# A change to a kernel

A Trainium2 kernel in raw Bass. Each change is traced through the code before it is run; then its result is given, and at the end why.

## The inputs

From the reference program:

~~~python
D_MODEL = 1024
BATCH = 1
SEQ = 1024
DEPTH = 1
MEM_LEN = 256
LN_EPS = 1e-5
DN_ALPHA = (2.0 * DEPTH) ** 0.25
DN_BETA = (8.0 * DEPTH) ** -0.25
DIL_GROUPS = ((128, 1), (512, 4), (2048, 16))
N_DIL_GROUPS = 3
DIL_HEADS = 4
DIL_HEAD_DIM = 128
DIL_WIDTH = DIL_HEADS * DIL_HEAD_DIM
DIL_GROUP_COLS = N_DIL_GROUPS * DIL_HEADS * DIL_HEAD_DIM
DIL_QKV_COLS = 3 * DIL_GROUP_COLS
DIL_BLOCK = 128
REL_BUCKETS = 32
REL_MAX_DIST = 2048
HG_HEADS = 4
HG_DK = 128
HG_DV = 128
HG_WIDTH = HG_HEADS * HG_DV
HG_COLS = 4 * HG_WIDTH
HG_I_OFF = DIL_QKV_COLS + HG_WIDTH
HG_CHUNK = 64
MEM_HEADS = 4
MEM_HEAD_DIM = 128
MEM_WIDTH = MEM_HEADS * MEM_HEAD_DIM
N_BRANCHES = 3
GATE_COLS = N_BRANCHES * D_MODEL
IN_COLS = DIL_QKV_COLS + HG_COLS + MEM_WIDTH + GATE_COLS
IN_SPLITS = (DIL_QKV_COLS, DIL_QKV_COLS + HG_COLS, DIL_QKV_COLS + HG_COLS + MEM_WIDTH)
PEER_HEADS = 8
PEER_N_KEYS = 128
PEER_N_EXPERTS = PEER_N_KEYS * PEER_N_KEYS
PEER_DHALF = 128
PEER_DKEY = 2 * PEER_DHALF
def setup_inputs(seed: int = 0) -> dict:
    key = jax.random.key(seed)
    ks = jax.random.split(key, 18)
    f32 = jnp.float32
    def nrm(k, shape, scale):
        return jax.random.normal(k, shape, f32) * scale
    col_scale = np.ones((IN_COLS,), np.float32)
    col_scale[2 * DIL_GROUP_COLS:3 * DIL_GROUP_COLS] = DN_BETA
    col_scale[HG_I_OFF:HG_I_OFF + HG_WIDTH] = DN_BETA
    mem_scale = np.concatenate([np.ones((MEM_WIDTH,)), np.full((MEM_WIDTH,), DN_BETA)]).astype(np.float32)
    d_inv = D_MODEL ** -0.5
    return {
        'x': nrm(ks[0], (BATCH, SEQ, D_MODEL), 1.0),
        'mem': nrm(ks[1], (BATCH, MEM_LEN, D_MODEL), 1.0),
        'w_in': nrm(ks[2], (DEPTH, D_MODEL, IN_COLS), d_inv) * jnp.asarray(col_scale),
        'b_gate': nrm(ks[3], (DEPTH, GATE_COLS), 0.1),
        'w_mem_kv': nrm(ks[4], (DEPTH, D_MODEL, 2 * MEM_WIDTH), d_inv) * jnp.asarray(mem_scale),
        'rel_bias': nrm(ks[5], (REL_BUCKETS, N_DIL_GROUPS * DIL_HEADS), 0.3),
        'hgrn_lb': nrm(ks[6], (DEPTH + 1, HG_HEADS * HG_DK), 0.1),
        'hgrn_norm_w': 1.0 + nrm(ks[7], (DEPTH, HG_WIDTH), 0.05),
        'w_branch': nrm(ks[8], (DEPTH, N_BRANCHES, DIL_WIDTH, D_MODEL), DIL_WIDTH ** -0.5 * DN_BETA),
        'w_out': nrm(ks[9], (DEPTH, D_MODEL, D_MODEL), d_inv * DN_BETA),
        'ln1_g': 1.0 + nrm(ks[10], (DEPTH, D_MODEL), 0.05),
        'ln1_b': nrm(ks[11], (DEPTH, D_MODEL), 0.02),
        'w_peer_q': nrm(ks[12], (DEPTH, D_MODEL, PEER_HEADS * PEER_DKEY), d_inv),
        'peer_sub_keys': nrm(ks[13], (DEPTH, PEER_HEADS, 2, PEER_N_KEYS, PEER_DHALF), PEER_DHALF ** -0.5),
        'peer_u': nrm(ks[14], (DEPTH, PEER_N_EXPERTS, D_MODEL), d_inv),
        'peer_v': nrm(ks[15], (DEPTH, PEER_N_EXPERTS, D_MODEL), DN_BETA),
        'ln2_g': 1.0 + nrm(ks[16], (DEPTH, D_MODEL), 0.05),
        'ln2_b': nrm(ks[17], (DEPTH, D_MODEL), 0.02),
    }
def setup_inputs(seed=0):
    import zlib
    import numpy as np
    out = dict(_drawn_inputs(seed))
    spreads = {}
    factors = {'b_gate': 3.343, 'rel_bias': 3.58, 'hgrn_norm_w': 3.003, 'ln2_b': 2.881}
    for name, (base, spread) in spreads.items():
        noise = np.random.default_rng([zlib.crc32(name.encode()), seed]).standard_normal(out[name].shape)
        drawn = base * np.exp(spread * noise) if base else spread * noise
        out[name] = __import__('jax').numpy.asarray(drawn.astype(out[name].dtype))
    for name, factor in factors.items():
        out[name] = (out[name] * factor).astype(out[name].dtype)
    return out
~~~

## The kernel

This version passes the check below. Parts that the changes do not touch are left out, as marked.

~~~python
import math
from contextlib import ExitStack
import numpy as np
import concourse.bass as bass
from concourse import mybir
F32 = mybir.dt.float32
F32R = mybir.dt.float32r
U32 = mybir.dt.uint32
ALU = mybir.AluOpType
ACT = mybir.ActivationFunctionType
AX = mybir.AxisListType.X
P = 128
S = 1024
D = 1024
KD = D // P
HALF = 512
NHALF = S // HALF
NB = HALF // P
NH = 4
# ... lines 20 to 22 left out
CH = 64
NCH = HALF // CH
PH = 8
# ... lines 26 to 37 left out
TOK = 4
# ... lines 39 to 47 left out
E_ROWS = 4
E_GROUPS = SLOTS // E_ROWS
E_MID, E_OUT, E_PQ = 8, 8, 8
G_OUT = E_MID * (D // P) // E_ROWS
G_PQ = G_OUT + E_OUT * (D // P // 2) // E_ROWS
C_Q, C_K, C_V = 0, G * NH * P, 2 * G * NH * P
C_HG = 3 * G * NH * P
C_MQ = C_HG + 4 * NH * P
C_GATE = C_MQ + NH * P
HEAD_TILES = [("f", C_HG), ("i", C_HG + 512), ("hq", C_HG + 1024), ("g", C_HG + 1536), ("mq", C_MQ)]
for _g in range(G):
# ... lines 59 to 64 stand in the diff
NT = T_PQ + 2 * PH
LATER = NT // 2 - T_MID // 2
def bucket_constants():
    exact = BUCKETS // 2
    onehot = np.zeros((BUCKETS, G, 384), np.float32)
    mask = np.zeros((NH, G, 384), np.float32)
    for g, dil in enumerate(DIL):
# ... lines 72 to 79 left out
def shape_constants():
    onehot, mask = bucket_constants()
    s, c = np.arange(P)[:, None], np.arange(P)[None, :]
    causal = ((s <= c) & (s // CH == c // CH)).astype(np.uint32)
    resets = (np.arange(HALF) % CH != 0).astype(np.float32)
    return {
# ... lines 86 to 88 left out
        "c_causal": np.tile(causal, (1, NB)),
# ... lines 90 to 94 left out
class Steps:
    def __init__(self, sem, names, seed=1):
        self.sem = sem
        self.seed = seed
        self.names = names
        self.n = len(names)
        self.at = {name: i + 1 for i, name in enumerate(names)}
        assert len(self.at) == self.n, "two steps of one name"
        self.emitted = 0
    def after(self, name, it):
        return (it + self.seed) * self.n + self.at[name]
    def mark(self, name):
        assert self.names[self.emitted % self.n] == name, (self.names[self.emitted % self.n], name)
        self.emitted += 1
        return self.sem, 1
# ... lines 110 to 114 left out
        self.before = {}
# ... lines 116 to 123 left out
DVE_HEAD = """fa key gm scan d1 inat qe ke d2 kl scm qa vt0 s0 s1 s2 s3 s4 s5 s6 s7 s8
# ... lines 125 to 127 left out
ACT_HEAD = """f i hq sg mq ln e1 e1n k0 e2 e3 kln q0 vn0 k1 x0_0 x0_1 x0_2 x0_3 ln0 xm_0 xm_1 xm_2 xm_3
# ... lines 129 to 143 left out
def layer(nc, A):
    x_d, out_d = A["x"], A["out"]
    w_in = A["w_in"].rearrange("l (k p) c -> p (l k) c", p=P)
    w_br = A["w_branch"].rearrange("l b (k p) c -> p (l b) k c", p=P)
    w_out = A["w_out"].rearrange("l (k p) c -> p (l k) c", p=P)
    w_pq = A["w_peer_q"].rearrange("l (k p) c -> p (l k) c", p=P)
# ... lines 150 to 167 left out
    with ctx:
        def sem(name):
            return ctx.enter_context(nc.semaphore(name))
        base = (nc.sbuf_base + 31) // 32 * 32
        top = [base, base]
        where = {}
        def at(name, shape, dt=F32, offset=None):
            size = (int(np.prod(shape[1:])) * 4 + 31) // 32 * 32
            if offset is None:
                offset = top[0]
# ... lines 178 to 188 left out
        causal = at("causal", [P, HALF], U32)
        resets = at("resets", [P, HALF])
        cols = at("cols", [P, 36])
        lbc = at("lbc", [P, 32])
        zero1 = at("zero1", [P, 1])
        state = at("state", [P, NH, P])
        km = at("km", [P, NH, MEM])
        vm = at("vm", [P, 2, NH * P])
        w_raw = [at(f"w_raw{i}", [P, KD, P]) for i in range(2)]
        w_hi = [at(f"w_hi{i}", [P, KD, P], F32R) for i in range(2)]
        w_lo = [at(f"w_lo{i}", [P, KD, P], F32R) for i in range(2)]
        x_hi = at("x_hi", [P, KD, HALF], F32R)
        x_lo = at("x_lo", [P, KD, HALF], F32R)
# ... lines 202 to 230 left out
        r_side = top[0]
# ... lines 232 to 238 left out
        o_hi = at("o_hi", [P, 3 * NH, HALF], F32R, offset=r_head)
        o_lo = at("o_lo", [P, 3 * NH, HALF], F32R)
        m_hi = at("m_hi", [P, KD, HALF], F32R)
        m_lo = at("m_lo", [P, KD, HALF], F32R)
        sgate = at("sgate", [P, 3, HALF])
        assert top[0] <= r_side
        macc = at("macc", [P, 2, HALF], offset=r_br)
# ... lines 246 to 248 left out
        r_top = top[0]
# ... lines 250 to 284 left out
        sk_n = at("sk_n", [P, 2 * PH, P])
        sk_t = at("sk_t", [P, 2 * PH, P])
        mem_n = at("mem_n", [P, 2, D])
        mem_t = at("mem_t", [P, KD, MEM])
        wkv = at("wkv", [P, KD, HALF])
        wvv = over("wvv", "x_hi", [P, KD, HALF])
        x_n = [at("x_n0", [P, NB, D], offset=r_side), at("x_n1", [P, NB, D], offset=r_top)]
        table = at("table", [P, ROWS, P], offset=r_c)
        u_ring = at("u_ring", [P, U_ROWS, D])
        score_in = at("score_in", [P, 2, 4, P])
        v_ring = at("v_ring", [P, V_TILES, D])
        h1 = at("h1", [P, D])
        res2 = at("res2", [P, D])
        g2 = at("g2", [P, D])
        b2 = at("b2", [P, D])
# ... lines 300 to 304 left out
        bst2 = at("bst2", [P, 2, 6])
        bmv2 = at("bmv2", [P, 4])
        assert top[0] <= where["coefe"]
# ... lines 308 to 313 stand in the diff
        def late_topk_tiles(free):
            def lay(name, buf, skip, shape, dt=F32):
                return nc.alloc_sbuf_tensor_at(name + "_own", list(shape), dt, offset=where[buf] + skip)
# ... lines 317 to 333 left out
            t.gsm = lay("gsm", "hot2_1", 1792, [P, 2, PH])
            t.gex = nc.alloc_sbuf_tensor_at("gex_own", [P, PH, TOPK], F32, offset=free)
            t.gout = nc.alloc_sbuf_tensor_at("gout_own", [P, SLOTS], F32, offset=free)
            t.first_head = [0] * 4
            return t
        assert where["hot1_1"] == where["hot1_0"] + 2 * D and where["bmv2"] + 32 + 4 * SLOTS <= where["coefe"]
        tk_tiles.append(late_topk_tiles(where["bmv2"] + 32))
        ps = [ctx.enter_context(nc.psum_tensor(f"ps{i}", [P, HALF], F32)) for i in range(6)]
# ... lines 342 to 345 left out
        const_in = sem("const_in")
        setup_in, kv_in = sem("setup_in"), sem("kv_in")
        bias_out = sem("bias_out")
# ... lines 349 to 354 stand in the diff
        hi_in = [sem(f"hi_in{i}") for i in range(2)]
        lo_in = [sem(f"lo_in{i}") for i in range(2)]
        hi_used = [sem(f"hi_used{i}") for i in range(2)]
        xn_in = sem("xn_in")
        stage = sem("stage")
        waited = sem("waited")
        PE = Steps(sem("pe_head"), PE_HEAD)
        V = Steps(sem("dve_head"), DVE_HEAD)
        AC = Steps(sem("act_head"), ACT_HEAD)
# ... lines 364 to 370 stand in the diff
        OA = Steps(sem("out_act"), "c0 c1".split())
        OV = Steps(sem("out_dve"), "r0 r1".split())
        res_in = sem("res_in")
        LV = Steps(sem("ln_dve"), [f"st{tb}" for tb in range(NB)] + [f"ag{tb}" for tb in range(NB)] + ["ep", "mg0", "rc", "sb0"]
                   + [f"{n}{tb}" for tb in range(1, NB) for n in ("mg", "sb")])
        LA = Steps(sem("ln_act"), ["sq"])
        h1_out = sem("h1_out")
        XP = Steps(sem("xt_pe"), [f"t{k}" for k in range(KD)])
        XA = Steps(sem("xt_act"), [f"hi{k}" for k in range(KD)])
        XV = Steps(sem("xt_dve"), [f"lo{k}" for k in range(KD)])
        QP = Steps(sem("pq_pe"), "Q0 Q1".split())
        QA = Steps(sem("pq_act"), "c0 c1".split())
        TP = Steps(sem("topk_pe"), [f"s{q}" for q in range(4)])
        TA = Steps(sem("topk_act"), ["ex"])
        TK = Steps(sem("topk_dve"), [f"{n}{q}" for q in range(4) for n in
                   "max at rest max2 at2 indf cand cmax cat crest cmax2 cat2 pos1_ pos2_ posf eq in got idx gsub".split()]
                   + "gsum grec gate".split())
# ... lines 388 to 393 left out
        e_in = [sem(f"e_in{s}") for s in range(E_ROWS)]
# ... lines 395 to 412 left out
        FA = Steps(sem("fin_act"), ["sq"], seed=0)
        FV = Steps(sem("fin_dve"), "st ag ep mg rc sb".split(), seed=0)
        p_out = sem("p_out")
        block = ctx.enter_context(nc.Block())
        def psum_by_residue(t, dil):
            return t.rearrange("p (j r) -> p r j", r=dil)
        def grouped(t, dil):
# ... lines 420 to 425 stand in the diff
            return dots_before(n, k) % U_ROWS
        def turn_item(n):
            return (NSUB + 1) * n
# ... lines 429 to 456 left out
        def cross(eng, n):
            eng.drain().then_inc(stage, 1)
            eng.wait_ge(stage, 3 * n)
# ... lines 460 to 463 left out
        def boundary(hf, k):
            return 2 + 6 * hf + k
        @block.sync
        def _(sp):
# ... lines 468 to 478 left out
            sp.dma_start(causal[:, :], A["c_causal"]).then_inc(const_in, 16)
# ... lines 480 to 492 left out
            with nc.allow_non_contiguous_dma(reason="rows of a diagonal-constant block"):
                for g in range(2):
                    for h in range(NH):
                        src = bass.AP(tensor=bias_skew.tensor, offset=(g * NH + h) * P * 384 + P - 1, ap=[[383, P], [1, 2 * P]])
                        sp.dma_start(tab[:, g * NH + h, :], src).then_inc(setup_dma, 16)
                        n += 1
                for h in range(NH):
                    for u in range(4):
                        src = bass.AP(tensor=bias_skew.tensor, offset=(2 * NH + h) * P * 384 + 31, ap=[[383, 32], [32, 2], [1, 32]])
                        dst = tab[32 * u:32 * u + 32, 2 * NH + h, :].rearrange("p (t k) -> p t k", t=2)[:, :, 32 * u:32 * u + 32]
                        sp.dma_start(dst, src).then_inc(setup_dma, 16)
# ... lines 504 to 512 left out
            assert SETUP_DMAS == 16 * n + 48
            sp.wait_ge(setup_dma, SETUP_DMAS)
            def save(n):
                sp.wait_ge(w_split[n % 2], 2 * (n // 2) + 4)
# ... lines 517 to 526 stand in the diff
                apart(sp)
                sp.dma_start(w_hi[b][:, :, :].bitcast(F32), hi).then_inc(hi_in[b], 16)
                sp.wait_ge(w_used[b], NT // 2 + m + 1)
                apart(sp)
                sp.dma_start(w_lo[b][:, :, :].bitcast(F32), lo).then_inc(lo_in[b], 16)
            def stored(n):
                return [t[bass.ds(n, 1)].rearrange("a p k c -> (a p) k c") for t in (wh_d, wl_d)]
# ... lines 534 to 539 left out
            def load_queries(hf, tb, q):
# ... lines 541 to 543 left out
                sp.dma_start(tk_tiles[hf].qs[q % 2][:, :, :],
                             qp_d[hf, 4 * q:4 * q + 4, :, bass.ds(P * tb, P)].rearrange("a p t -> p a t")).then_inc(qs_in[q % 2], 16)
            def load_topk():
                sp.dma_start(tk_tiles[0].skt[:, :, :], subkeys_t).then_inc(tk_in, 16)
                sp.dma_start(tk_tiles[0].iota[:, :], A["c_iota"]).then_inc(tk_in, 16)
                for t in range(2):
                    sp.wait_ge(qp_out[t], 16 * PH + 16)
            def edges(hf, h, it, g):
                sp.wait_ge(PE.sem, PE.after(f"pv{g}", it - 1))
                apart(sp)
                sp.wait_ge(V.sem, V.after(("l0b", "l1b", "l2b")[g], it - 1))
                apart(sp)
                if g == 0:
                    sp.dma_start(bias[:, 0, :], bias_tabs[1, bass.ds(h, 1)].rearrange("a p k -> (a p) k")).then_inc(edge_in[g], 16)
                sp.dma_start(bias[:, g + 1, :], bias_tabs[hf, bass.ds(g * NH + h, 1)].rearrange("a p k -> (a p) k")).then_inc(edge_in[g], 16)
                if hf == 1:
                    c = HALF - P if g == 0 else 0
                    sp.dma_start(kp[g][:, :], kspill[g, bass.ds(h, 1), :, c:HALF].rearrange("a p k -> (a p) k")).then_inc(edge_in[g], 16)
                    sp.dma_start(vp[g][:, :], vspill[g, bass.ds(h, 1), :, c:HALF].rearrange("a p k -> (a p) k")).then_inc(edge_in[g], 16)
            def load_ln(hf):
                sp.wait_ge(stage, 3 * boundary(hf, 2))
# ... lines 565 to 585 stand in the diff
                    for t, (name, c0) in enumerate(HEAD_TILES):
                        n = NT_HEAD * h + t
                        if name[0] == "k":
                            edges(0, h, h, int(name[1]))
                        if n >= 2:
                            save(n - 2)
# ... lines 592 to 606 stand in the diff
                            load_queries(0, h, (0, 1, 4, 7).index(t))
# ... lines 608 to 624 stand in the diff
                else:
                    second_half()
                sp.wait_ge(stage, 3 * boundary(hf, 3))
                sp.dma_start(h1_d[NB * hf:NB * hf + NB].rearrange("b p d -> p b d"), res[:, :, :]).then_inc(h1_out, 16)
# ... lines 629 to 631 left out
                else:
                    sp.wait_ge(stage, 3 * boundary(1, 4))
# ... lines 634 to 650 left out
            for p in range(NBLK + 1):
                for i in range(NTILE):
# ... lines 653 to 658 left out
                    if i == PICK_TILE + HALF_T and p + 3 < NBLK:
# ... lines 660 to 663 left out
                        if p == 1:
                            sp.dma_start(g2[:, :], A["ln2_g"].to_broadcast([P, D])).then_inc(par_in, 16)
                            sp.dma_start(b2[:, :], A["ln2_b"].to_broadcast([P, D])).then_inc(par_in, 16)
# ... lines 667 to 677 left out
            sp.wait_ge(p_out, 16 * NBLK)
        @block.gpsimd
        def _(pool):
            for b in range(2):
# ... lines 682 to 690 stand in the diff
                pool.wait_ge(w_used[b], m + 1)
                apart(pool)
# ... lines 693 to 699 stand in the diff
                    pool.wait_ge(e_dots, E_ROWS * g + s + 1)
                    if s == 0:
                        pool.wait_ge(e_blk, 48)
                        pool.tensor_copy(icole[:, r, :], pidxe[:, bass.ds(slot + k, E_ROWS)]).then_inc(e_idx, 1)
                        pool.wait_ge(e_idx, g + 1)
                    apart(pool)
                    pool.indirect_dma_start(out=e_ring[:, s, :], out_offset=None, in_=u_tab,
                                            in_offset=bass.IndirectOffsetOnAxis(ap=icole[:, r, s:s + 1], axis=0)).then_inc(e_in[s], 16)
            with pool.Fori(0, NH) as h:
                for t in range(NT_HEAD):
                    split_hi_lo(t % 2, NT_HEAD // 2 * h + t // 2)
            for hf in range(NHALF):
# ... lines 712 to 728 stand in the diff
            for n in range(1, NBLK):
                pool.wait_ge(pk_in[n % 2], 32 * (n // 2) + 32)
                for k in range(SLOTS):
                    pool.wait_ge(u_dots, dots_before(n, k) + 1)
                    pool.indirect_dma_start(
                        out=u_ring[:, slot_of(n, k), :], out_offset=None, in_=u_tab,
                        in_offset=bass.IndirectOffsetOnAxis(ap=pidx[n % 2][:, k:k + 1], axis=0)).then_inc(u_in[slot_of(n, k)], 16)
        @block.tensor
        def _(pe):
            pe.sem_inc(PE.sem, PE.n)
            for st in (MP, OP, XP, QP, TP):
# ... lines 740 to 777 left out
            def tile(n, hi, lo, k_n, out, ready=False):
                b, m = n
                if ready:
                    pe.wait_ge(hi_in[b], 16 * (m - NT // 2) + 16)
                else:
                    pe.wait_ge(w_split[b], 2 * (m - hf * (T_MID // 2)) + 3)
                for k in range(k_n):
                    first = pe.matmul(out, w_hi[b][:, k, :], hi[:, k, :], start=(k == 0), stop=False)
                    if k == 0:
                        first.then_inc(w_used[1 - b], 1)
                    pe.matmul(out, w_hi[b][:, k, :], lo[:, k, :], start=False, stop=False)
                if ready:
                    pe.wait_ge(lo_in[b], 16 * (m - NT // 2) + 16)
                else:
                    pe.wait_ge(w_split[b], 2 * (m - hf * (T_MID // 2)) + 4)
                for k in range(k_n):
                    last = pe.matmul(out, w_lo[b][:, k, :], hi[:, k, :], start=False, stop=(k == k_n - 1))
                    if ready and k == 0:
                        last.then_inc(hi_used[b], 1)
                return last
# ... lines 798 to 811 left out
            def transposed_half(src, it):
                for k in range(KD):
                    if k >= 4:
                        pe.wait_ge(XV.sem, XV.after(f"lo{k - 4}", it))
                    transposes(ps[turn_bank(k, it)], [src[:, tb, P * k:P * k + P] for tb in range(NB)]).then_inc(*XP.mark(f"t{k}"))
# ... lines 817 to 824 left out
            for hf in range(NHALF):
                t0 = hf * NT // 2
# ... lines 827 to 829 left out
                with pe.Fori(0, NH) as h:
# ... lines 831 to 840 left out
                    def project(t):
                        name, _ = HEAD_TILES[t]
# ... lines 843 to 973 left out
                    values(1, 0)
                    a("pn2")
                    prob_t(1, "2", 0)
# ... lines 977 to 998 stand in the diff
                        last.then_inc(e_raised, 1)
                with pe.Fori(1, KD) as j:
                    for t in range(NT_MID):
                        gated(j, t)
                cross(pe, boundary(hf, 2))
                with pe.Fori(0, KD // 2) as e:
                    it = KD // 2 * hf + e
                    for t in range(2):
                        pe.wait_ge(OA.sem, OA.after(f"c{t}", it - 1))
                        tile((t, t0 + T_OUT // 2 + e), m_hi, m_lo, KD, ps[t][:, :]).then_inc(*OP.mark(f"O{t}"))
# ... lines 1009 to 1013 left out
                cross(pe, boundary(hf, 3))
                with pe.Fori(0, PH // 2) as e2:
                    for e, t in ((2 * e2 + u, t) for u in range(2) for t in range(2)):
                        it = PH * hf + e
                        pe.wait_ge(QA.sem, QA.after(f"c{t}", it - 1))
                        tile((t, t0 + T_PQ // 2 + e), x_hi, x_lo, KD, ps[t][:, :]).then_inc(*QP.mark(f"Q{t}"))
                cross(pe, boundary(hf, 4))
                if hf == 0:
                    cross(pe, boundary(hf, 5))
# ... lines 1023 to 1110 left out
        def _(act):
            act.sem_inc(AC.sem, AC.n)
# ... lines 1113 to 1119 left out
            act.activation(cols[:, :], ps[0][:, 0:36], ACT.Copy).then_inc(setup_act, 1)
# ... lines 1121 to 1124 left out
            for q in range(4):
                act.wait_ge(setup_pe, 5 + q)
                act.activation(sk_t[:, 4 * q:4 * q + 4, :].rearrange("p a n -> p (a n)"), ps[4 + q % 2][:, :], ACT.Copy).then_inc(setup_act, 1)
            for q in range(4):
                act.wait_ge(setup_pe, 9 + q)
                act.activation(mem_t[:, 2 * q:2 * q + 2, :].rearrange("p a m -> p (a m)"), ps[6 + q % 2][:, :], ACT.Copy).then_inc(setup_act, 1)
            act.wait_ge(setup_pe, 13)
            for j in range(2):
                act.activation(km[:, 2 * j:2 * j + 2, :].rearrange("p a m -> p (a m)"), ps[j][:, :], ACT.Copy).then_inc(setup_act, 1)
            act.wait_ge(setup_pe, 14)
            for m in range(2):
                act.activation(vm[:, m, :], ps[2 + m][:, :], ACT.Copy).then_inc(setup_act, 1)
            cross(act, 1)
            def split_hi(it):
# ... lines 1139 to 1150 stand in the diff
            def store_topk(hf, tb):
                it = NB * hf + tb
                act.wait_ge(TK.sem, TK.after("gate", it))
                apart(act)
                act.dma_start(idx_d[bass.ds(it, 1)].rearrange("a p k -> (a p) k"), tk_tiles[hf].idxu[:, :]).then_inc(tk_out, 16)
                act.dma_start(gate_d[bass.ds(it, 1)].rearrange("a p k -> (a p) k"), tk_tiles[hf].gout[:, :]).then_inc(tk_out, 16)
# ... lines 1157 to 1159 left out
            for hf in range(NHALF):
                t0 = hf * NT // 2
                split_hi(2 * hf)
                cross(act, boundary(hf, 0))
                with act.Fori(0, NH) as h:
# ... lines 1165 to 1167 left out
                    def v(name, back=0):
                        act.wait_ge(V.sem, V.after(name, it - back))
                    def me(name):
                        act.wait_ge(AC.sem, AC.after(name, it))
                    def copy(step, out, in_, func=ACT.Copy, **kw):
                        return act.activation(out, in_, func, **kw).then_inc(*AC.mark(step))
# ... lines 1174 to 1180 left out
                    def exps(g, i, source, tag):
                        for b in range(NB):
                            act.activation(prob[i][:, b, :], source(b), ACT.Exp, bias=stat[:, g, 0, b:b + 1],
                                           scale=(SCALE if tag == "m" else 1.0), accum_out=stat[:, g, 1, b:b + 1]).then_inc(*AC.mark(f"x{tag}_{b}"))
                    def normalise(g, tag, i):
# ... lines 1186 to 1188 left out
                        last.then_inc(*AC.mark("pn" + tag))
# ... lines 1190 to 1197 left out
                    def spill(g):
                        if hf == 0:
                            me(f"vn{g}")
                            act.dma_start(kspill[g, bass.ds(h, 1)].rearrange("a p k -> (a p) k"), k_t[:, g, :]).then_inc(spilled[g], 16)
                            act.dma_start(vspill[g, bass.ds(h, 1)].rearrange("a p k -> (a p) k"), v_n[:, g, :]).then_inc(spilled[g], 16)
# ... lines 1203 to 1311 left out
                    me("er1")
                    copy("er2", msum[:, :], msum[:, :], ACT.Exp, scale=-1.0)
                    if hf == 1:
                        store_topk(0, h)
# ... lines 1316 to 1337 stand in the diff
                        act.activation(mixt[:, t, :], ps[t][:, :], ACT.Copy).then_inc(*OA.mark(f"c{t}"))
                act.wait_ge(LV.sem, LV.after("ep", hf))
                act.activation(bmv[:, :, 3:4], bmv[:, :, 2:3], ACT.Sqrt).then_inc(*LA.mark("sq"))
                split_hi(2 * hf + 1)
                cross(act, boundary(hf, 3))
                def query(e, t):
                    it = PH * hf + e
                    act.wait_ge(QP.sem, QP.after(f"Q{t}", it))
                    act.wait_ge(qp_out[t], 16 * it + 16)
                    act.activation(qst[t][:, :], ps[t][:, :], ACT.Copy).then_inc(*QA.mark(f"c{t}"))
# ... lines 1348 to 1360 stand in the diff
                    e_gelus()
                cross(act, boundary(hf, 4))
                if hf == 0:
                    cross(act, boundary(hf, 5))
            def turn_out(n):
# ... lines 1366 to 1368 left out
                act.activation(by_slot[:, :, :].rearrange("p a t -> p (a t)"), build_bank(turn_item(n))[:, 0:3 * P], ACT.Copy).then_inc(build_out, 1)
            def scale(n, sub):
                t0 = TOK * sub
                act.wait_ge(hot_one, NSUB * n + sub + 1)
                for m in range(TOK):
                    last = act.activation(hot1[sub % 2][:, m, :], hot1[sub % 2][:, m, :], ACT.Copy, scale=by_slot[:, 2, t0 + m:t0 + m + 1])
                last.then_inc(hot_scaled, 1)
            def pair_out(n, sub):
                t0, r0 = TOK * sub, first_row(n)
                near = min(P, ROWS - r0)
                src = build_bank(pair_item(n, sub))[:, :].rearrange("p (t i) -> p t i", i=P)
                act.wait_ge(paired, NSUB * n + sub + 1)
                if n == 0 and sub == 0:
                    for t in range(2):
                        act.wait_ge(qp_out[t], 16 * PH * NHALF + 16)
                last = act.activation(table[:, r0:r0 + near, t0:t0 + TOK].rearrange("p i t -> p t i"), src[:, :, 0:near], ACT.Copy)
# ... lines 1385 to 1399 left out
            def high_parts(p, i):
# ... lines 1401 to 1409 left out
                act.activation(split_v[m % 2][0][:, :], v_ring[:, j % V_TILES, :], ACT.Copy).then_inc(high_made, 1)
# ... lines 1411 to 1442 left out
        def _(dve):
            dve.sem_inc(V.sem, V.n)
# ... lines 1445 to 1448 left out
            dve.sem_inc(e_dots, E_ROWS)
# ... lines 1450 to 1487 left out
                def mark(name):
                    return TK.mark(f"{name}{q}")
# ... lines 1490 to 1589 left out
            for hf in range(NHALF):
# ... lines 1591 to 1601 left out
                with dve.Fori(0, NH) as h:
# ... lines 1603 to 1676 left out
                    for c in range(NCH):
# ... lines 1678 to 1681 left out
                        dve.scalar_tensor_tensor(out=out, in0=chain[:, c, :], scalar=he3[:, CH * c + CH - 1:CH * c + CH],
                                                 in1=job(f"u{c % 2}")[:, P * (c // 2):P * (c // 2) + P], op0=ALU.mult, op1=ALU.add).then_inc(*V.mark(f"s{c + 1}"))
# ... lines 1684 to 1693 left out
                    for j in range(2):
                        p(f"qm{'ab'[j]}")
                        dve.tensor_reduce(out=stat[:, 3, 3, 2 * j:2 * j + 2], in_=pairs(f"qm{'ab'[j]}"), axis=AX, op=ALU.max).then_inc(*V.mark(f"mxm{'ab'[j]}"))
                    me("mxmb")
                    dve.tensor_scalar(out=stat[:, 3, 0, :], in0=stat[:, 3, 3, :], scalar1=-SCALE, scalar2=None, op0=ALU.mult).then_inc(*V.mark("nmm"))
# ... lines 1699 to 1704 left out
                    dve.scalar_tensor_tensor(out=ht[:, :], in0=job("ho")[:, :], scalar=cols[:, head_col(32)], in1=hg[:, :],
                                             op0=ALU.mult, op1=ALU.mult).then_inc(*V.mark("ho1"))
# ... lines 1707 to 1716 left out
                    dve.tensor_copy(ptc[1][:, :], job("p0c")[:, :]).then_inc(*V.mark("c0c"))
# ... lines 1718 to 1720 left out
                    dve.tensor_copy(ptc[0][:, :], job("pmc")[:, :]).then_inc(*V.mark("cmc"))
# ... lines 1722 to 1732 left out
                    dve.tensor_copy(ptc[0][:, :], job("p1c")[:, :]).then_inc(*V.mark("c1c"))
# ... lines 1734 to 1737 left out
                    dve.tensor_copy(ptc[1][:, :], job("p2c")[:, :]).then_inc(*V.mark("c2c"))
# ... lines 1739 to 1750 left out
                    tt("ew", og[:, :, :], og[:, :, :], lseb[:, :, :], ALU.mult)
# ... lines 1752 to 1757 left out
                    tt("eo", branch[:, head_col(0), :].rearrange("p a t -> p (a t)"), og[:, 0, :], msum[:, :], ALU.mult)
                cross(dve, boundary(hf, 1))
                for b in range(3):
                    part = slice(NH * b, NH * b + NH)
                    dve.tensor_copy(o_hi[:, part, :], branch[:, part, :]).then_inc(o_split, 1)
                    dve.wait_ge(o_split, 6 * hf + 2 * b + 1)
                    dve.tensor_tensor(out=o_lo[:, part, :], in0=branch[:, part, :], in1=o_hi[:, part, :].bitcast(F32), op=ALU.subtract).then_inc(o_split, 1)
                dve.wait_ge(o_split, 6 * hf + 6)
                apart(dve)
                with dve.Fori(0, KD) as j:
                    it = KD * hf + j
                    def m(name):
                        dve.wait_ge(MV.sem, MV.after(name, it))
                    for b in range(3):
                        if hf == 1:
                            e_rows(2 * b, 2 * b + 2, E_MID // E_ROWS * j, E_MID * j)
                        dve.wait_ge(MA.sem, MA.after(f"s{b}", it))
# ... lines 1775 to 1781 stand in the diff
                            m(f"a{b}")
                    if hf == 1:
                        e_rows(6, 8, E_MID // E_ROWS * j, E_MID * j)
                    mh = m_hi[:, bass.ds(j, 1), :].rearrange("p a t -> p (a t)")
                    ml = m_lo[:, bass.ds(j, 1), :].rearrange("p a t -> p (a t)")
                    dve.tensor_copy(mh, macc[:, 0, :]).then_inc(*MV.mark("hi"))
                    m("hi")
                    dve.tensor_tensor(out=ml, in0=macc[:, 0, :], in1=mh.bitcast(F32), op=ALU.subtract).then_inc(*MV.mark("lo"))
                cross(dve, boundary(hf, 2))
                dve.wait_ge(res_in, 48 * (hf + 1))
                def out_rows(first, last):
                    with dve.Fori(first, last) as e:
                        it = KD // 2 * hf + e
                        for t in range(2):
                            if hf == 1:
                                e_rows(4 * t, 4 * t + 4, G_OUT + E_OUT // E_ROWS * e, E_ROWS * G_OUT + E_OUT * e)
                            dve.wait_ge(OP.sem, OP.after(f"T{t}", it))
                            r = res[:, :, bass.ds(2 * P * e + P * t, P)]
                            dve.scalar_tensor_tensor(out=r, in0=r, scalar=ALPHA, in1=ps[2 + t][:, :].rearrange("p (b c) -> p b c", b=NB),
                                                     op0=ALU.mult, op1=ALU.add).then_inc(*OV.mark(f"r{t}"))
# ... lines 1802 to 1817 left out
                for tb in range(NB):
                    dve.scalar_tensor_tensor(out=res[:, tb, :], in0=res[:, tb, :], scalar=bmv[:, tb, 0:1], in1=ln_g[:, :],
                                             op0=ALU.subtract, op1=ALU.mult).then_inc(*LV.mark(f"mg{tb}"))
# ... lines 1821 to 1825 left out
                    dve.scalar_tensor_tensor(out=res[:, tb, :], in0=res[:, tb, :], scalar=bmv[:, tb, 3:4], in1=ln_b[:, :],
                                             op0=ALU.mult, op1=ALU.add).then_inc(*LV.mark(f"sb{tb}"))
# ... lines 1828 to 1845 left out
            def hots(n, sub):
                t0 = TOK * sub
# ... lines 1848 to 1859 left out
            def dot(n, k):
# ... lines 1861 to 1863 left out
                dve.tensor_tensor_reduce(out=u_ring[:, slot_of(n, k), :], in0=u_ring[:, slot_of(n, k), :], in1=h1_up[:, :, :].rearrange("p c n -> p (c n)"),
                                         scale=1.0, scalar=0.0, op0=ALU.mult, op1=ALU.add, accum_out=coef[:, k:k + 1]).then_inc(u_dots, 1)
            def coefficients(n):
                dve.wait_ge(u_gelu, n)
                dve.tensor_tensor(out=coef[:, :], in0=coef[:, :], in1=pgate[n % 2][:, :], op=ALU.mult).then_inc(u_coef, 1)
# ... lines 1869 to 1952 left out
~~~

## The check

Each version is built for the chip and then run in the instruction-level simulator with its race detector on. The run must end, and the outputs must be finite and agree with the reference within bounds. A version can fail by a data race, a semaphore race, a deadlock, NaN or inf, wrong values, a read of memory that it has not written, or a refusal by the build. The simulator fills memory that was never written with NaN and refuses most reads of bytes that still belong to an earlier tile.

## Change 1, to the kernel above

~~~diff
--- before.py
+++ after.py
@@ -59,6 +59,7 @@
     HEAD_TILES += [(f"k{_g}", C_K + 512 * _g), (f"v{_g}", C_V + 512 * _g), (f"q{_g}", C_Q + 512 * _g)]
 NT_HEAD = len(HEAD_TILES)
 NT_MID = 6
+MID_K = [D // P] * 3 + [4] * 3
 T_MID = NH * NT_HEAD
 T_OUT = T_MID + KD * NT_MID
 T_PQ = T_OUT + KD
@@ -308,6 +309,14 @@
         key_u = at("key_u", [P, 2, SLOTS], U32, offset=where["hot2_0"])
         key_f = at("key_f", [P, 2, SLOTS], offset=where["hot2_1"])
         coef = coefe
+        def raw_at(name, offset, k):
+            return nc.alloc_sbuf_tensor_at(name, [P, k, P], F32, offset=offset)
+        assert where["state"] + 12 * NH * P <= where["w_raw0"] and where["causal"] + 4 * KD * P <= where["cols"]
+        raw_mid = [[raw_at(f"raw_mid{hf}_{t}", o, MID_K[t]) for t, o in zip(range(2, NT_MID), offsets)] for hf, offsets in enumerate((
+            [r_side + 2048 * i for i in (0, 2, 3, 4)],
+            [where["causal"]] + [where["state"] + 2048 * i for i in range(3)]))]
+        raw_pq = [raw_at(f"raw_pq{b}", r_top + 4 * NB * D + 4096 * b, KD) for b in range(2)]
+        assert r_top + 4 * NB * D + 8192 <= where["m_hi"]
         split_v = [[nc.alloc_sbuf_tensor_at(f"split_v{part}_{i}", [P, D], F32R, offset=where["u_ring"] + (2 * i + part) * D * 4)
                     for part in range(2)] for i in range(2)]
         split_c = [nc.alloc_sbuf_tensor_at(f"split_c{i}", [P, 2, 2, P], F32R, offset=where[f"hot1_{i}"]) for i in range(2)]
@@ -349,6 +358,8 @@
         setup_dma = sem("setup_dma")
         setup_pe, setup_act, setup_dve = sem("setup_pe"), sem("setup_act"), sem("setup_dve")
         w_landed = [sem(f"w_landed{i}") for i in range(2)]
+        raw_in = [sem(f"raw_in{t}") for t in range(2, NT_MID)]
+        raw_pq_in = [sem(f"raw_pq_in{b}") for b in range(2)]
         w_split = [sem(f"w_split{i}") for i in range(2)]
         w_used = [sem(f"w_used{i}") for i in range(2)]
         w_saved = [sem(f"w_saved{i}") for i in range(2)]
@@ -364,7 +375,7 @@
         BY = {"A": AC, "V": V}
         edge_in = [sem(f"edge_in{g}") for g in range(G)]
         spilled = [sem(f"spilled{g}") for g in range(G)]
-        MP = Steps(sem("mid_pe"), "G0 B0 G1 B1 G2 B2".split())
+        MP = Steps(sem("mid_pe"), "G0 G1 G2 B0 B1 B2".split())
         MA = Steps(sem("mid_act"), "s0 s1 s2".split())
         MV = Steps(sem("mid_dve"), "g0 g1 a1 g2 a2 hi lo".split())
         OP = Steps(sem("out_pe"), "O0 O1 T0 T1".split())
@@ -420,6 +431,18 @@
             return t.rearrange("p (r j) -> p r j", r=dil)
         def apart(eng):
             eng.sem_inc(waited, 1)
+        def first_raw(hf):
+            return T_MID // 2 + hf * (T_MID // 2 + KD + KD // 2 + PH // 2)
+        def mid_raw(hf, j, t):
+            if t < 2:
+                return w_raw[t], w_landed[t], 16 * (first_raw(hf) + j) + 16
+            return raw_mid[hf][t - 2], raw_in[t - 2], 16 * (KD * hf + j) + 16
+        def out_raw(hf, e, t):
+            return w_raw[t], w_landed[t], 16 * (first_raw(hf) + KD + e) + 16
+        def pq_raw(hf, half, odd, t):
+            if odd:
+                return raw_pq[t], raw_pq_in[t], 16 * (PH // 2 * hf + half) + 16
+            return w_raw[t], w_landed[t], 16 * (first_raw(hf) + KD + KD // 2 + half) + 16
         def dots_before(n, k):
             return SLOTS * (n - 1) + k
         def slot_of(n, k):
@@ -517,10 +540,11 @@
                 apart(sp)
                 sp.dma_start(wh_d[n], w_hi[n % 2][:, :, :].bitcast(F32)).then_inc(w_saved[n % 2], 16)
                 sp.dma_start(wl_d[n], w_lo[n % 2][:, :, :].bitcast(F32)).then_inc(w_saved[n % 2], 16)
-            def weight(b, m, src, k=KD):
-                sp.wait_ge(w_split[b], 2 * m + 2)
+            def weight(b, m, raw, src, behind, k=KD):
+                buf, landed, _ = raw
+                sp.wait_ge(w_split[b], 2 * (m - behind) + 4)
                 apart(sp)
-                sp.dma_start(w_raw[b][:, 0:k, :], src).then_inc(w_landed[b], 16)
+                sp.dma_start(buf[:, 0:k, :], src).then_inc(landed, 16)
             def ready(b, m, src):
                 hi, lo = src
                 sp.wait_ge(hi_used[b], m + 1)
@@ -565,21 +589,20 @@
                 sp.dma_start(res[:, :, :], x_d[0, hf * HALF:(hf + 1) * HALF, :].rearrange("(b p) d -> p b d", p=P)).then_inc(res_in, 16)
                 sp.dma_start(ln_g[:, :], A["ln1_g"].to_broadcast([P, D])).then_inc(res_in, 16)
                 sp.dma_start(ln_b[:, :], A["ln1_b"].to_broadcast([P, D])).then_inc(res_in, 16)
-            def mid_weight(skip, j, t):
-                b, m = t // 2, T_MID // 2 + NT_MID // 2 * j + t // 2
-                if t % 2 == 0:
-                    weight(t % 2, skip + m, w_in[:, :, bass.ds(C_GATE + b * D + P * j, P)])
-                else:
-                    weight(t % 2, skip + m, w_br[:, b, :, bass.ds(P * j, P)], NH)
-            def late_weights(hf, skip):
+            def mid_weight(hf, j, t, behind):
+                b, m = t % 3, LATER * hf + T_MID // 2 + NT_MID // 2 * j + t // 2
+                src = w_in[:, :, bass.ds(C_GATE + b * D + P * j, P)] if t < 3 else w_br[:, b, :, bass.ds(P * j, P)]
+                weight(t % 2, m, mid_raw(hf, j, t), src, behind, MID_K[t])
+            def late_weights(hf):
                 for e in range(KD // 2):
                     if e == 1:
                         load_ln(hf)
                     for t in range(2):
-                        weight(t, skip + T_OUT // 2 + e, w_out[:, :, 2 * P * e + P * t:2 * P * e + P * t + P])
-                with sp.Fori(0, PH) as e:
+                        weight(t, LATER * hf + T_OUT // 2 + e, out_raw(hf, e, t), w_out[:, :, 2 * P * e + P * t:2 * P * e + P * t + P], 1 if e else 3)
+                for e in range(PH):
                     for t in range(2):
-                        weight(t, skip + T_PQ // 2 + e, w_pq[:, :, bass.ds(2 * P * e + P * t, P)])
+                        weight(t, LATER * hf + T_PQ // 2 + e, pq_raw(hf, e // 2, e % 2, t),
+                               w_pq[:, :, 2 * P * e + P * t:2 * P * e + P * t + P], 2 if e else 1)
             def first_half():
                 sp.wait_ge(stage, 3 * (boundary(0, 0) - 1))
                 for h in range(NH):
@@ -592,15 +615,19 @@
                         sp.dma_start(w_raw[n % 2][:, :, :], w_in[:, :, c0 + P * h:c0 + P * h + P]).then_inc(w_landed[n % 2], 16)
                 for n in (T_MID - 2, T_MID - 1):
                     save(n)
-                with sp.Fori(0, KD) as j:
+                for t in range(NT_MID):
+                    mid_weight(0, 0, t, 1 if t < 2 else 3)
+                with sp.Fori(1, KD) as j:
                     for t in range(NT_MID):
-                        mid_weight(0, j, t)
-                late_weights(0, 0)
+                        mid_weight(0, j, t, 3)
+                late_weights(0)
             def second_half():
                 sp.wait_ge(stage, 3 * (boundary(1, 0) - 1))
                 for b in range(2):
                     sp.wait_ge(w_saved[b], 32 * (T_MID // 2) + 32)
                 load_topk()
+                for t in range(2):
+                    mid_weight(1, 0, t, 1)
                 with sp.Fori(0, NH) as h:
                     for t, (name, c0) in enumerate(HEAD_TILES):
                         if t in (0, 1, 4, 7):
@@ -608,17 +635,16 @@
                         if name[0] == "k":
                             edges(1, h, NH + h, int(name[1]))
                         ready(t % 2, NT_HEAD // 2 * h + t // 2, stored(NT_HEAD * h + t))
-                for t in range(2):
-                    mid_weight(LATER, 0, t)
+                sp.wait_ge(stage, 3 * boundary(1, 1))
+                mid_weight(1, 0, 2, 3)
                 sp.wait_ge(tk_out, 32 * NB + 32)
-                sp.wait_ge(stage, 3 * boundary(1, 1))
                 load_e_block()
-                for t in range(2, NT_MID):
-                    mid_weight(LATER, 0, t)
+                for t in range(3, NT_MID):
+                    mid_weight(1, 0, t, 3)
                 with sp.Fori(1, KD) as j:
                     for t in range(NT_MID):
-                        mid_weight(LATER, j, t)
-                late_weights(1, LATER)
+                        mid_weight(1, j, t, 3)
+                late_weights(1)
             for hf in range(NHALF):
                 if hf == 0:
                     first_half()
@@ -682,9 +708,9 @@
                 pool.sem_inc(w_split[b], 2)
             pool.memset(zero1[:, :], 0.0).then_inc(zero_set, 1)
             pool.wait_ge(zero_set, 1)
-            def split_lo_only(b, m, k=KD):
+            def split_lo_only(b, m, raw, k=KD):
                 pool.wait_ge(w_split[b], 2 * m + 3)
-                pool.tensor_tensor(out=w_lo[b][:, 0:k, :], in0=w_raw[b][:, 0:k, :], in1=w_hi[b][:, 0:k, :].bitcast(F32),
+                pool.tensor_tensor(out=w_lo[b][:, 0:k, :], in0=raw[:, 0:k, :], in1=w_hi[b][:, 0:k, :].bitcast(F32),
                                    op=ALU.subtract).then_inc(w_split[b], 1)
             def split_hi_lo(b, m):
                 pool.wait_ge(w_landed[b], 16 * m + 16)
@@ -693,7 +719,7 @@
                 pool.wait_ge(w_saved[b], 32 * m + 32)
                 pool.tensor_tensor(out=w_hi[b][:, :, :], in0=w_raw[b][:, :, :],
                                    in1=zero1[:, :].unsqueeze(2).to_broadcast([P, KD, P]), op=ALU.add).then_inc(w_split[b], 1)
-                split_lo_only(b, m)
+                split_lo_only(b, m, w_raw[b])
             def u_rows(first, last, group, slot):
                 for k in range(first, last):
                     s, r, g = k % E_ROWS, k // E_ROWS % 2, group + k // E_ROWS
@@ -712,17 +738,17 @@
                 t0 = LATER * hf
                 with pool.Fori(0, KD) as j:
                     for t in range(NT_MID):
-                        split_lo_only(t % 2, t0 + T_MID // 2 + NT_MID // 2 * j + t // 2, KD if t % 2 == 0 else NH)
-                        if hf == 1:
-                            u_rows(E_MID * t // NT_MID, E_MID * (t + 1) // NT_MID, E_MID // E_ROWS * j, E_MID * j)
+                        split_lo_only(t % 2, t0 + T_MID // 2 + NT_MID // 2 * j + t // 2, mid_raw(hf, j, t)[0], MID_K[t])
+                        if hf == 1 and t >= 2:
+                            u_rows(E_MID * (t - 2) // 4, E_MID * (t - 1) // 4, E_MID // E_ROWS * j, E_MID * j)
                 with pool.Fori(0, KD // 2) as e:
                     for t in range(2):
-                        split_lo_only(t, t0 + T_OUT // 2 + e)
+                        split_lo_only(t, t0 + T_OUT // 2 + e, w_raw[t])
                         if hf == 1:
                             u_rows(E_OUT * t // 2, E_OUT * (t + 1) // 2, G_OUT + E_OUT // E_ROWS * e, E_ROWS * G_OUT + E_OUT * e)
                 with pool.Fori(0, PH // 2) as e:
                     for t in range(4):
-                        split_lo_only(t % 2, t0 + T_PQ // 2 + 2 * e + t // 2)
+                        split_lo_only(t % 2, t0 + T_PQ // 2 + 2 * e + t // 2, pq_raw(hf, e, t // 2, t % 2)[0])
                         if hf == 1:
                             u_rows(E_PQ * t // 4, E_PQ * (t + 1) // 4, G_PQ + E_PQ // E_ROWS * e, E_ROWS * G_PQ + E_PQ * e)
             pool.wait_ge(stage, 3 * boundary(1, 4))
@@ -977,22 +1003,26 @@
                     prob_t(1, "2", 1)
                     lse_rows(2)
                     values(2, 1)
-                cross(pe, boundary(hf, 1))
                 def gated(j, t):
                     it = KD * hf + j
-                    b, name = t // 2, f"{'GB'[t % 2]}{t // 2}"
+                    b = t % 3
                     n = (t % 2, t0 + T_MID // 2 + NT_MID // 2 * j + t // 2)
-                    if t % 2 == 0:
-                        pe.wait_ge(MA.sem, MA.after(f"s{(b - 1) % 3}", it - (b == 0)))
-                        last = tile(n, x_hi, x_lo, KD, ps[0][:, :])
+                    if t < 3:
+                        pe.wait_ge(MA.sem, MA.after(f"s{b}", it - 1))
+                        last = tile(n, x_hi, x_lo, KD, ps[b][:, :])
                     else:
-                        pe.wait_ge(MV.sem, MV.after(f"g{(b - 1) % 3}", it - (b == 0)))
+                        pe.wait_ge(MV.sem, MV.after(f"g{b}", it - 1))
                         pe.wait_ge(o_split, 6 * hf + 2 * b + 2)
-                        last = tile(n, o_hi[:, NH * b:NH * b + NH, :], o_lo[:, NH * b:NH * b + NH, :], NH, ps[1][:, :])
-                    last.then_inc(*MP.mark(name))
-                for t in range(NT_MID):
+                        last = tile(n, o_hi[:, NH * b:NH * b + NH, :], o_lo[:, NH * b:NH * b + NH, :], NH, ps[3 + b][:, :])
+                    last.then_inc(*MP.mark(f"{'GB'[t // 3]}{b}"))
+                pe.wait_ge(V.sem, V.after("vt2", NH * hf + NH - 1))
+                gated(0, 0)
+                pe.wait_ge(AC.sem, AC.after("q2", NH * hf + NH - 1))
+                gated(0, 1)
+                cross(pe, boundary(hf, 1))
+                for t in range(2, NT_MID):
                     gated(0, t)
-                    if hf == 1 and t == 0:
+                    if hf == 1 and t == 2:
                         pe.wait_ge(e_blk, 48)
                         for c in range(2):
                             last = pe.matmul(h1_up[:, c, :], ident[:, :], h1e[:, HALF * c:HALF * c + HALF], start=True, stop=True)
@@ -1139,12 +1169,13 @@
                 for k in range(KD):
                     act.wait_ge(XP.sem, XP.after(f"t{k}", it))
                     act.activation(x_hi[:, k, :], ps[turn_bank(k, it)][:, :], ACT.Copy).then_inc(*XA.mark(f"hi{k}"))
-            def weight_hi(b, m, k=KD):
-                act.wait_ge(w_landed[b], 16 * (m - hf * (T_MID // 2)) + 16)
+            def weight_hi(b, m, raw, k=KD):
+                buf, landed, count = raw
+                act.wait_ge(landed, count)
                 act.wait_ge(w_used[b], m + 1)
                 apart(act)
                 act.wait_ge(w_saved[b], 32 * (T_MID // 2) + 32)
-                act.activation(w_hi[b][:, 0:k, :], w_raw[b][:, 0:k, :], ACT.Copy).then_inc(w_split[b], 1)
+                act.activation(w_hi[b][:, 0:k, :], buf[:, 0:k, :], ACT.Copy).then_inc(w_split[b], 1)
             def gate_exps(hf, tb):
                 act.wait_ge(TK.sem, TK.after("gsub3", NB * hf + tb))
                 act.activation(tk_tiles[hf].gex[:, :, :], tk_tiles[hf].gex[:, :, :], ACT.Exp).then_inc(*TA.mark("ex"))
@@ -1316,22 +1347,30 @@
                 if hf == 0:
                     for g in range(G):
                         act.wait_ge(spilled[g], 32 * NH + 32)
-                cross(act, boundary(hf, 1))
-                with act.Fori(0, KD) as j:
+                def mid_hi(j, t):
+                    weight_hi(t % 2, t0 + T_MID // 2 + NT_MID // 2 * j + t // 2, mid_raw(hf, j, t), MID_K[t])
+                def mid_gates(j):
                     it = KD * hf + j
                     for b in range(3):
-                        n = t0 + T_MID // 2 + NT_MID // 2 * j + b
-                        weight_hi(0, n)
-                        weight_hi(1, n, NH)
                         act.wait_ge(MP.sem, MP.after(f"G{b}", it))
                         act.wait_ge(MV.sem, MV.after(f"g{b}", it - 1))
-                        act.activation(sgate[:, b, :], ps[0][:, :], ACT.Sigmoid,
+                        act.activation(sgate[:, b, :], ps[b][:, :], ACT.Sigmoid,
                                        bias=cols[:, bass.ds(KD * b + j, 1)]).then_inc(*MA.mark(f"s{b}"))
+                        mid_hi(j, 3 + b)
+                for t in range(2):
+                    mid_hi(0, t)
+                cross(act, boundary(hf, 1))
+                mid_hi(0, 2)
+                mid_gates(0)
+                with act.Fori(1, KD) as j:
+                    for t in range(3):
+                        mid_hi(j, t)
+                    mid_gates(j)
                 cross(act, boundary(hf, 2))
                 with act.Fori(0, KD // 2) as e:
                     it = KD // 2 * hf + e
                     for t in range(2):
-                        weight_hi(t, t0 + T_OUT // 2 + e)
+                        weight_hi(t, t0 + T_OUT // 2 + e, out_raw(hf, e, t))
                     for t in range(2):
                         act.wait_ge(OP.sem, OP.after(f"O{t}", it))
                         act.wait_ge(OP.sem, OP.after(f"T{t}", it - 1))
@@ -1348,13 +1387,15 @@
                     act.wait_ge(QA.sem, QA.after(f"c{t}", it))
                     apart(act)
                     act.dma_start(qp_d[hf, bass.ds(2 * e + t, 1)].rearrange("a p k -> (a p) k"), qst[t][:, :]).then_inc(qp_out[t], 16)
-                weight_hi(0, t0 + T_PQ // 2)
-                weight_hi(1, t0 + T_PQ // 2)
+                def query_hi(e, t):
+                    weight_hi(t, t0 + T_PQ // 2 + e, pq_raw(hf, e // 2, e % 2, t))
+                query_hi(0, 0)
+                query_hi(0, 1)
                 query(0, 0)
-                with act.Fori(1, PH) as e:
-                    weight_hi(0, t0 + T_PQ // 2 + e)
+                for e in range(1, PH):
+                    query_hi(e, 0)
                     query(e - 1, 1)
-                    weight_hi(1, t0 + T_PQ // 2 + e)
+                    query_hi(e, 1)
                     query(e, 0)
                 query(PH - 1, 1)
                 if hf == 1:
@@ -1775,7 +1816,7 @@
                         dve.wait_ge(MP.sem, MP.after(f"B{b}", it))
                         if b == 0:
                             dve.wait_ge(MV.sem, MV.after("lo", it - 1))
-                        dve.tensor_tensor(out=macc[:, min(b, 1), :], in0=ps[1][:, :], in1=sgate[:, b, :], op=ALU.mult).then_inc(*MV.mark(f"g{b}"))
+                        dve.tensor_tensor(out=macc[:, min(b, 1), :], in0=ps[3 + b][:, :], in1=sgate[:, b, :], op=ALU.mult).then_inc(*MV.mark(f"g{b}"))
                         if b:
                             m(f"g{b}")
                             dve.tensor_tensor(out=macc[:, 0, :], in0=macc[:, 0, :], in1=macc[:, 1, :], op=ALU.add).then_inc(*MV.mark(f"a{b}"))
~~~

### Trace

1. Hunks in the diff's order.
- `MID_K = [8,8,8,4,4,4]`: mid tiles become G0 G1 G2 B0 B1 B2.
- `raw_mid`, `raw_pq`: SBUF views over r_side, causal/resets, state/km/vm, and r_top+16384.
- Semaphores `raw_in` (4) and `raw_pq_in` (2) are added.
- `MP` gets the new step order.
- Helpers `mid_raw`, `out_raw`, `pq_raw` return a buffer, a semaphore and a count; `first_raw` returns only a number used in their `w_landed` counts.
- SP `weight` takes `raw` and `behind`; `mid_weight`, `late_weights`, `first_half` and `second_half` follow it.
- Pool `split_lo_only` takes the raw buffer; the `u_rows` split changes.
- PE `gated` uses ps[0..2] for gates and ps[3..5] for branches; two tiles move ahead of the cross at boundary 1.
- ACT `weight_hi` takes `raw`; `mid_hi`, `mid_gates` and `query_hi` are new, and two `mid_hi` precede the cross.
- DVE reads `ps[3 + b]`.

2. Constants. `HEAD_TILES` has 5 entries plus 3 for each of 3 groups, so NT_HEAD=14. T_MID=56, T_OUT=56+48=104, T_PQ=112, NT=128, LATER=64-28=36. Per weight buffer and half, the head has 28 tiles, mid 24, out 4 and pq 8.

3. Views. In half 0, `raw_mid` lies at r_side+0 (8·128·4=4096 bytes), then +4096, +6144 and +8192 (2048 each), which are disjoint. In half 1, causal plus resets is 4096 bytes, matching the assert against `cols`; state plus 3·2048 is 6144 bytes and is asserted to end before w_raw0. `raw_pq` is 2·4096 bytes, behind the 16384 bytes of x_n1. What else the left-out lines place at r_side and r_top is not visible.

4. Does SP overwrite a raw buffer too early? `sp.wait_ge(w_split[b], 2 * (m - behind) + 4)`: w_split is seeded with 2 and gains 2 per tile, so 2x+4 means tile x is fully split.
- Mid j=0, t=0: m=28, behind 1, wait 58, so tile 27 has been read.
- Mid j=4, t=0: m=40, behind 3, tile 37, the previous w_raw[0] user.
- Mid j=7, t=5: m=51, behind 3, tile 48, the previous user of that buffer.
- Out e=0: m=52, behind 3, tile 49, the last mid user of w_raw.
- Out e=3: m=55, behind 1.
- Pq e=0: m=56, behind 1, tile 55. Pq e=1: m=57, tile 55. Pq e=7: m=63, tile 61, the previous raw_pq user.
- Half 1, mid t=0: m=36+28=64, behind 1, tile 63, past tile 62 that last used w_raw.

These reuse distances hold.

5. Do the half-0 landing counts agree? `w_landed[b]` gets 28 head landings, then one per j (`if t < 2`). ACT waits for 16·(28+j)+16: 464 at j=0, 528 at j=4, 576 at j=7. The DMAs bring 29, 33 and 36 landings, which agree. Out: first_raw+8+e gives 16·37=592 at e=0, the 37th landing. Pq, even e: 28+8+4+half gives 656 at half 0 and 704 at half 3. The total is 28+8+4+4=44 landings, or 704. `raw_in[t]` waits for 16·j+16 and `raw_pq_in` for 16·half+16, one landing each. Only one DMA per semaphore is outstanding, since the next waits for a split, so the skill page on DMA's warning about mixed completion counts does not bite.

6. Half-1 landing counts. `first_raw(hf)` is `T_MID // 2 + hf * (T_MID // 2 + KD + KD // 2 + PH // 2)`. For hf=1: 28 + (28+8+4+4) = 72. Who raises w_landed between 704 and the first half-1 mid tile? The half-1 head loads through `ready(...)`, which writes w_hi and w_lo and raises `hi_in` and `lo_in`, never w_landed. The old wait confirms this: `16 * (m - hf * (T_MID // 2)) + 16` with m=92 gave 16·65, and old half 0 made exactly 28+24+4+8=64 landings. So head tiles count once, and half 1's first mid tile is landing 45, worth 720.
ACT's `mid_hi(0, 0)` at hf=1 calls `weight_hi(0, 92, mid_raw(1, 0, 0), 8)`, whose `landed` wait is 16·(72+0)+16 = 1168.

7. Could later landings reach 1168? Half 1 adds at most 8+4+4=16 on each buffer: 60·16=960. Even those are blocked. SP issues t=0 and t=1 of j=0 before the half-1 head, giving 720 on each, and then reaches `sp.wait_ge(stage, 3 * boundary(1, 1))`. ACT is stuck before `cross(act, boundary(hf, 1))`, so its share of stage is missing. No printed line seeds w_landed, and a left-out seed would have broken the old count. PE waits in `gated(0, 0)` for a w_split that needs ACT's high part; Pool waits at `w_split[b] >= 2 * m + 3` with m=64, 131, while w_split stays at 2·63+4=130. The block closes on every schedule.

8. Remaining hunks: PE before the cross. Tile (0,0) writes ps[0] after `vt2` and tile (0,1) writes ps[1] after `q2`. Which late head jobs share those banks is left out, and the two waits are chosen from that list, so this stays an unconfirmed risk. PE's steps G0 G1 G2 B0 B1 B2 match `'GB'[t // 3]` with b=t%3. ACT order per j: high parts of t=0,1,2, then s0, hi3, s1, hi4, s2, hi5. PE's tile t=3 needs hi3, which ACT makes after s0, which needs only G0; no cycle appears.

9. Buffer w_hi reuse: ACT waits `w_used[b] >= m+1`, raised by the first matmul of the other buffer's tile. That matmul follows all matmuls of the previous tile on this buffer, and the skill page on TensorE says matmuls complete in program order. At the half-0 early tile, `mid_hi(0,0)` has m=28 and waits for 29, which the last head tile supplies.

10. Pool's operands are all SBUF, legal for that engine. ACT reads fp32 and writes F32R as before. `u_rows` for t=2..5 covers 0-2, 2-4, 4-6 and 6-8, so all 8 are covered. DVE reads ps[3], ps[4] and ps[5] after `B{b}`, and PE rewrites them after `g{b}` of the previous trip.

11. Half-0 raw tiles t=2..5 are loaded before boundary(0,1) with only a w_split wait. A live head buffer at r_side would be a race, but the one printed tenant is x_n0, read by the transposes ahead of boundary(0,0), and SP's `first_half` starts after a stage wait. The unseen lines 232 to 238 leave a small chance.

12. Weighing: the wait for 1168 on a semaphore that stops at 720 is certain on every schedule and hangs the run in the second half, before any second-half mid tile. Possible races in half 0 (ps[0]/ps[1] early writes, r_side tenants) would come sooner but nothing printed shows one. The forecast is a deadlock.

Verdict before the run: it deadlocks (chance of passing: 2 in 100).

### Result

The version deadlocked.

~~~text
DeadlockException: Deadlock detected!
simulate(): machine quiescent with 48 timeline(s) still parked — deadlock:
  core 0 I-1126: parked on SemWait { wait: SyncWait { sync_type: semaphore, id: 129, ant_name: Some("stage"), wait_mode: sem_ge_imm, wait_value: Some(27), wait_reg: None }, receive_overhead_ns: 0 }
  core 0 I-16074: parked on SemWait { wait: SyncWait { sync_type: semaphore, id: 108, ant_name: Some("w_landed0"), wait_mode: sem_ge_imm, wait_value: Some(1168), wait_reg: None }, receive_overhead_ns: 4 }
  core 0 I-20132: parked on SemWait { wait: SyncWait { sync_type: semaphore, id: 129, ant_name: Some("stage"), wait_mode: sem_ge_imm, wait_value: Some(27), wait_reg: None }, receive_overhead_ns: 7 }
  core 0 I-2825: parked on SemWait { wait: SyncWait { sync_type: semaphore, id: 116, ant_name: Some("w_split0"), wait_mode: sem_ge_reg, wait_value: None, wait_reg: Some("Pool_tmp_2822") }, receive_overhead_ns: 35 }
[cut]
~~~

## Trying a fix

Steps 6 and 7 found it: `w_landed0` is parked at 1168, from `first_raw(1)` = 72, where landing 45 gives 720; `stage` 27 is boundary(1, 1). The repair must drop the second head count in `first_raw`, which feeds every `w_landed` target; `raw_in` and `raw_pq_in` already count correctly.

~~~diff
--- before.py
+++ after.py
@@ -433,5 +433,5 @@
             eng.sem_inc(waited, 1)
         def first_raw(hf):
-            return T_MID // 2 + hf * (T_MID // 2 + KD + KD // 2 + PH // 2)
+            return T_MID // 2 + hf * (KD + KD // 2 + PH // 2)
         def mid_raw(hf, j, t):
             if t < 2:
~~~

With `first_raw(1)` = 28 + 16 = 44, the second half waits for 720 first and for 960 last, which its 16 landings per buffer supply; half 0 is unchanged. The main risk was hidden by the hang: second-half loads of `w_raw` now precede the head, and left-out top-k tiles might share those bytes. The views over `causal`, `state` and `raw_pq` are also untested there. No printed line shows a conflict, so a pass is likely. Chance of passing: 84 in 100.

The patched version passed the check.

The pass confirms the count of 720 and that no second fault showed in the second half; the patched version was not run on a chip. The patch cures the fault and gives up nothing. The cause's "feeds every `w_landed` target" is too wide: Pool's head wait `16 * m + 16` does not use `first_raw`. The forecast's risk of shared top-k bytes was a guess at left-out lines, and the hang did not hide it: ACT's wait for 1168 stands behind its whole second-half head, whose `ready` tiles SP loads only after it has issued the two early `w_raw` loads.

## Why change 1 failed

The rule comes from the code: a wait passes only if the increments that can still happen while it is parked bring the semaphore to its value. Before the change, `16 * (m - hf * (T_MID // 2)) + 16` with m=92 gave 1040, the 65th landing after 64; the subtraction of one head's tiles protected it there. As the total of all second-half landings stays below the failing target, a chip would hang too, by the same arithmetic.

The trace in hindsight. The forecast was right, and steps 6 and 7 decided it. The message prints no value for the 720 that they compute. Step 11 closes too loosely with "starts after a stage wait": that wait is `3 * (boundary(0, 0) - 1)` = 3, while boundary(0, 0) needs 6, so it does not order the x_n0 transposes. The printed guard is the wait on `w_split` for tile 26 or later, likely reached only through PE's head matmuls. Step 8's "which needs only G0" is too short: `mid_gates` makes `s0` wait also for `g0` of the trip before, which closes no cycle. Step 1 lists `vm` under the views, but `state` (2048 bytes) and `km` (4096 bytes, with 256 memory rows) already fill the 6144 bytes, so the views end before `vm` if `at` packs its tiles in order. Steps 8 (the ps[0] and ps[1] head jobs), 9 (the seed of `w_used`) and 11 (r_side tenants) rested on left-out lines. The patched version keeps all of those lines and passed the simulator, which settles those doubts for the checker only.

To carry over. When a change replaces a tile-number wait by a helper that counts landings per semaphore, sum the DMAs that really increment that semaphore in each half, and check the helper at the first tile of the second half, where head tiles may load through other semaphores.
